# A change to a kernel

A Trainium2 kernel in raw Bass. Each change is traced through the code before it is run; then its result is given, and at the end why.

## The inputs

From the reference program:

~~~python
D_MODEL = 1024
BATCH = 1
SEQ = 256
DEPTH = 2
CHUNK = 64
Q_BLOCK = 128
A_HEADS = 8
A_HEAD_DIM = 64
A_WIDTH = A_HEADS * A_HEAD_DIM
IDX_HEADS = 8
IDX_DIM = 64
TOPK_MAX = 256
B_WIDTH = 512
B_GROUPS = 8
SHORT_CONV = 3
C_WIDTH = 512
POOL_WINDOWS = (2, 4, 8, 16)
C_GROUPS = len(POOL_WINDOWS)
C_GROUP_DIM = C_WIDTH // C_GROUPS
D_HEADS = 8
D_NOPE = 64
D_ROPE = 32
D_V = 64
Q_LORA = 384
KV_LORA = 256
ROPE_BASE = 10000.0
D_FF = 2816
FFN_CONV = 3
LN_EPS = 1e-5
RMS_EPS = 1e-6
DN_ALPHA = (2 * DEPTH) ** 0.25
DN_BETA = (8 * DEPTH) ** -0.25
NEG = -1e30
EVEN_SIZES = (A_WIDTH, A_WIDTH, A_WIDTH, IDX_HEADS * IDX_DIM, IDX_DIM, IDX_HEADS,
              B_WIDTH, B_WIDTH, B_WIDTH)
EVEN_IN = sum(EVEN_SIZES)
EVEN_OUT = A_WIDTH + B_WIDTH
ODD_SIZES = (C_WIDTH, Q_LORA, KV_LORA, D_ROPE)
ODD_IN = sum(ODD_SIZES)
ODD_OUT = C_WIDTH + D_HEADS * D_V
N_EVEN = (DEPTH + 1) // 2
N_ODD = DEPTH // 2
DEPTH_2 = 1
HEAD_DIM = 64
N_HEADS_SB = 8
N_HEADS_FOX = 8
N_HEADS_MOBA = 8
def setup_inputs(seed=0):
    out = dict(first_inputs(seed))
    for name, value in second_inputs(seed + 1).items():
        if name != "x":
            out[name + "_2"] = value
    return out
def setup_inputs(seed=0):
    import zlib
    import numpy as np
    out = dict(_drawn_inputs(seed))
    spreads = {}
    factors = {'ada_b': 3.943,
     'ln_mix_g': 3.239,
     'ln_mix_b': 2.726,
     'ln_ffn_g': 3.396,
     'ln_ffn_b': 3.044,
     'q_norm_g': 8.0,
     'w_uq': 3.067,
     'kv_norm_g': 8.0,
     'norm_mix_2': 4.403,
     'norm_mlp_2': 9.459,
     'norm_final_2': 7.376}
    for name, (base, spread) in spreads.items():
        noise = np.random.default_rng([zlib.crc32(name.encode()), seed]).standard_normal(out[name].shape)
        drawn = base * np.exp(spread * noise) if base else spread * noise
        out[name] = __import__('jax').numpy.asarray(drawn.astype(out[name].dtype))
    for name, factor in factors.items():
        out[name] = (out[name] * factor).astype(out[name].dtype)
    return out
~~~

## The kernel

This version passes the check below. Parts that the changes do not touch are left out, as marked.

~~~python
from contextlib import ExitStack
import numpy as np
import concourse.bass as bass
from concourse import mybir
ALU = mybir.AluOpType
ACT = mybir.ActivationFunctionType
AX = mybir.AxisListType
F32 = mybir.dt.float32
F32R = mybir.dt.float32r
P = 128
S = 256
TT = S // P
D = 1024
KD = D // P
# ... lines 15 to 18 left out
D_FF = 2816
# ... lines 20 to 38 left out
UC = 256
CHUNKW = KD * UC
AC = 512
MOD_BLOCKS = 6 * D // AC
CONST_AT = {}
def shape_constants():
# ... lines 45 to 53 left out
    parts = {
# ... lines 55 to 73 left out
DSA, MLA, FOX, MOBA = range(4)
ATT_SET = {DSA: 0, MLA: 0, FOX: 0, MOBA: 1}
def build(nc, W, consts, out):
    units = []
    def unit(name, src, c0, n, nkt):
        units.append(dict(name=name, width=nkt * n, n=n, nkt=nkt, src=src, c0=c0, kind="cols"))
        return len(units) - 1
    def slot(g):
        return CHUNKW // 2 * (g // 2 % 2) if units[g]["width"] <= CHUNKW // 2 and units[g]["name"] != "ffn2" else 0
# ... lines 83 to 91 left out
    G_QI = [unit("qi", ev_in, 1536 + UC * j, UC, KD) for j in range(2)]
    G_KI = unit("ki", ev_in, 1984, 192, KD)
    G_QKV = {DSA: [unit("qkv", ev_in, UC * j, UC, KD) for j in range(6)]}
# ... lines 95 to 97 left out
        units.append(dict(name="cx", width=CHUNKW, src=ev_in, c0=(2632 + P * b, 3144 + P * b), kind="pair"))
    G_BG = [unit("bg", ev_in, 2120 + UC * j, UC, KD) for j in range(2)]
    G_EO = [unit("ev_out", W["ev_w_out"][0], UC * j, UC, KD) for j in range(4)]
    def ffn_units(f, w_up, nb, half):
        g0 = len(units)
# ... lines 103 to 109 left out
    G_Z = [unit("z", od_in, 512, 256, KD), unit("z", od_in, 768, 256, KD), unit("z", od_in, 1024, 160, KD)]
# ... lines 111 to 113 left out
    def head_unit(name, src, h0, nh, c0, nc_, nkt):
        units.append(dict(name=name, width=nkt * nh * nc_, n=nh * nc_, nh=nh, hc=nc_, h0=h0, c0=c0, nkt=nkt,
                          src=src, kind="heads"))
# ... lines 117 to 123 left out
    G_F = unit("f", w2in, 3072, P, KD)
    G_QKV[FOX] = [unit("qkv", w2in, 1536 + UC * j, UC, KD) for j in range(6)]
    G_QKV[MOBA] = [unit("qkv", w2in, 3080 + UC * j, UC, KD) for j in range(6)]
# ... lines 127 to 136 left out
    FFN_NB = [NB_FF, NB_FF, NB_FF2]
# ... lines 138 to 197 left out
    with ctx:
        def sb(name, shape, dt=F32):
            return ctx.enter_context(nc.sbuf_tensor(name, shape, dt))
        def sem(name):
            return ctx.enter_context(nc.semaphore(name))
        raw = [sb(f"raw{i}", [P, CHUNKW]) for i in range(2)]
        uh = [sb(f"unit_hi{i}", [P, CHUNKW], F32R) for i in range(2)]
        ul = [sb(f"unit_lo{i}", [P, CHUNKW], F32R) for i in range(2)]
# ... lines 206 to 209 left out
        hh = sb("h_hi", [P, KD, S], F32R)
        hl = sb("h_lo", [P, KD, S], F32R)
        hf = sb("h_full", [P, KD, S])
# ... lines 213 to 302 left out
        f_t = [hf[0:8, i, :] for i in range(4)]
        bank = [ctx.enter_context(nc.psum_tensor(f"bank{i}", [P, 512], F32)) for i in range(8)]
        bank_full = [sem(f"bank_full{i}") for i in range(8)]
        bank_free = [sem(f"bank_free{i}") for i in range(8)]
        raw_in = [sem(f"raw_in{i}") for i in range(4)]
        rawd_in = [sem(f"rawd_in{i}") for i in range(2)]
        ada_in = [sem(f"ada_in{i}") for i in range(2)]
        mod_in = [sem(f"mod_in{i}") for i in range(2)]
        hi_up, lo_up, hi_dn, lo_dn = sem("hi_up"), sem("lo_up"), sem("hi_dn"), sem("lo_dn")
        down_done = sem("down_done")
        c_in, stage_in, const_in, x_in, ln_in, pw_in, out_done = (sem(n) for n in (
            "c_in", "stage_in", "const_in", "x_in", "ln_in", "pool_w_in", "out_done"))
        grow_in = [sem(f"gate_rows_in{i}") for i in range(2)]
        dve_chain, act_chain, pool_chain = sem("dve_chain"), sem("act_chain"), sem("pool_chain")
# ... lines 317 to 323 stand in the diff
        cg_ready, yb_hi = sem("cg_ready"), sem("yb_hi")
        tap_done, gate_done, silu_done, prod_done, act_hi, act_lo = (sem(n) for n in (
            "tap_done", "gate_done", "silu_done", "prod_done", "act_hi", "act_lo"))
        lat_sq, lat_norm, lat_hi, lat_lo = sem("lat_sq"), sem("lat_norm"), sem("lat_hi"), sem("lat_lo")
        pool_ready, pool_hi, pool_lo, rot_ready, pool_zero = (sem(n) for n in (
            "pool_ready", "pool_hi", "pool_lo", "rot_ready", "pool_zero"))
        pool_mixed, pool_scaled = sem("pool_mixed"), sem("pool_scaled")
        f_log, c_ready = sem("f_log"), sem("c_ready")
        z_ready, soft_log, w_ready = sem("z_ready"), sem("soft_log"), sem("w_ready")
        gate_ready, mix_ready, mix_hi = sem("gate_ready"), sem("mix_ready"), sem("mix_hi")
        ATT_N = {DSA: 0, MLA: 1, FOX: 2, MOBA: 3, "stick": 4}
        ATT_OUT = {DSA: (yh[:, 0:4, :], yl[:, 0:4, :]), MLA: (yh[:, 4:8, :], yl[:, 4:8, :]),
                   FOX: (o_h[1], o_l[1]), MOBA: (o_h[2], o_l[2]), "stick": (o_h[0], o_l[0])}
        def att_count(a, h):
            return HEADS * ATT_N[a] + h + 1
        def full(eng, name):
            b, _, k = turns[name]
            eng.wait_ge(bank_full[b], k)
            return bank[b]
        def evacuated(eng, name):
            b, k, _ = turns[name]
            eng.wait_ge(bank_free[b], k + 1)
        def free(name):
            return bank_free[turns[name][0]]
        def unit_full(eng, g):
            eng.wait_ge(bank_full[4 + g % 2], g // 2 + 1)
# ... lines 350 to 354 left out
        class Chain:
            def __init__(self, eng, semaphore):
                self.eng, self.sem, self.base, self.k = eng, semaphore, 0, 0
            def mark(self, ins):
                self.k += 1
                ins.then_inc(self.sem, 1)
                return self.k
            def need(self, k):
                self.eng.wait_ge(self.sem, self.base + k)
# ... lines 364 to 372 left out
        def halves(units_, counts):
            parts = iter([(g, part) for g in units_ for part in range(2)])
            return [[next(parts) for _ in range(n)] for n in counts]
        FILL = {DSA: [[(G_BG[0], 0), (G_BG[0], 1)], [(G_BG[1], 0)], [(G_BG[1], 1)], [], [], [], [], []],
                MLA: [[(None, 0), (None, 1)], [], [], [], [], [], [], []],
                FOX: halves(G_QKV[MOBA], (3, 1, 2, 1, 2, 1, 1, 1)), MOBA: halves(G_QKVS, (3, 1, 2, 1, 2, 1, 1, 1)),
                "stick": halves(G_GATE[:10], (3, 2, 3, 2, 3, 2, 3, 2))}
        DONE = {a: [[g for g, part in fill if part == 1] for fill in f] for a, f in FILL.items()}
# ... lines 381 to 401 left out
        def rows(a):
# ... lines 403 to 424 left out
        def _(sp_):
            def load_unit(g):
                u, s, at, landed = units[g], g % 2, slot(g), raw_in[landing(g)]
                if before(g) >= 0:
                    sp_.wait_ge(lo_up, before(g) + 1)
                if u["kind"] == "pair":
                    dst = raw[s][:, :].rearrange("p (t a n) -> p t a n", t=KD, a=2)
                    for a in range(2):
                        src = u["src"][:, u["c0"][a]:u["c0"][a] + P].rearrange("(t p) n -> p t n", p=P)
                        sp_.dma_start(dst[:, :, a, :], src).then_inc(landed, 16)
                elif u["kind"] == "heads":
                    nkt, n = u["nkt"], u["n"]
                    for t in range(nkt):
                        dst = raw[s][:, at + t * n:at + (t + 1) * n].rearrange("p (h c) -> p h c", h=u["nh"])
                        src = u["src"][t * P:(t + 1) * P, u["h0"]:u["h0"] + u["nh"], u["c0"]:u["c0"] + u["hc"]]
                        sp_.dma_start(dst, src).then_inc(landed, 16)
                else:
                    nkt, n = u["nkt"], u["n"]
                    dst = raw[s][:, at:at + nkt * n].rearrange("p (t n) -> p t n", t=nkt)
                    src = u["src"][:, u["c0"]:u["c0"] + n].rearrange("(t p) n -> p t n", p=P)
                    m = nkt // 2
                    for a, b in ((0, m), (m, nkt)):
                        sp_.dma_start(dst[:, a:b, :], src[:, a:b, :]).then_inc(landed, 16)
# ... lines 448 to 489 left out
            def load_up(f, b, i, k):
                g0 = FFN_G0[f]
                s, u = (g0 + k) % 2, units[g0]
                sp_.wait_ge(lo_up, b + (g0 - 1))
                if u["kind"] == "pair":
                    dst = raw[s][:, :].rearrange("p (t a n) -> p t a n", t=KD, a=2)
                    for a in range(2):
                        src = u["src"][:, bass.ds(b * P + a * D_FF, P)].rearrange("(t p) n -> p t n", p=P)
                        sp_.dma_start(dst[:, :, a, :], src).then_inc(raw_in[s], 16)
                else:
                    dst = raw[s][:, 0:KD * P].rearrange("p (t n) -> p t n", t=KD)
                    for a in range(2):
                        src = u["src"][a * 512:(a + 1) * 512, bass.ds(b * P, P)].rearrange("(t p) n -> p t n", p=P)
                        sp_.dma_start(dst[:, 4 * a:4 * a + 4, :], src).then_inc(raw_in[s], 16)
# ... lines 504 to 524 left out
            for g in G_Z[:2]:
                load_unit(g)
            load_ada(SUM_AFTER[1])
            for g in G_Z[2:] + G_U:
# ... lines 529 to 536 left out
            for g in range(G_F, FFN_G0[2]):
# ... lines 538 to 545 left out
        for g, u in enumerate(units):
            raw_loads[landing(g)] += 16 * (u["nkt"] if u["kind"] == "heads" else 2)
            raw_need.append(raw_loads[landing(g)])
        @block.gpsimd
        def _(pool):
            def lo_unit(g):
# ... lines 552 to 554 left out
                w = slice(slot(g), slot(g) + units[g]["width"])
                nc.gpsimd.tensor_tensor(ul[g % 2][:, w], raw[g % 2][:, w], uh[g % 2][:, w].bitcast(F32),
                                        ALU.subtract).then_inc(lo_up, 1)
            def lo_down(d):
                pool.wait_ge(hi_dn, d + 1)
                s = d % 2
                nc.gpsimd.tensor_tensor(down[:, s, 1, :], rawd[s][:, :], down[:, s, 0, :].bitcast(F32),
                                        ALU.subtract).then_inc(lo_dn, 1)
            def power(n, src, w, eps):
                pool.wait_ge(var_ready, n + 1)
                nc.gpsimd.tensor_scalar(rstd[:, 0:w], src, eps, None, ALU.add).then_inc(pool_chain, 1)
# ... lines 566 to 576 stand in the diff
                lo_down(d0)
                def body(i, k):
                    b = 2 * i + k
                    s = (g0 + k) % 2
                    pool.wait_ge(hi_up, b + (g0 + 3))
                    nc.gpsimd.tensor_tensor(ul[s][:, 0:w], raw[s][:, 0:w], uh[s][:, 0:w].bitcast(F32),
                                            ALU.subtract).then_inc(lo_up, 1)
# ... lines 584 to 589 left out
                lo_unit(g0 + nb)
                lo_down(d0 + nb - 1)
            nc.gpsimd.memset(half_neg, -0.5).then_inc(pool_chain, 1)
            for dst, src in STAGED:
                pool.dma_start(dst, src).then_inc(stage_in, 16)
# ... lines 595 to 608 left out
            lo_unit(G_Z[1])
            for g in range(G_Z[0] + 2, G_U[-1]):
                lo_unit(g)
            evacuated(pool, ("modr", 1, 0, 1))
# ... lines 613 to 616 left out
            for g in range(G_Z[-1] + 3, G_OO[-1] + 2):
# ... lines 618 to 623 left out
            lo_unit(G_F + 1)
            power(5, ssq, 2, D * RMS_EPS)
            h_low(4)
            for g in range(G_F + 2, G_WO[-1] + 2):
# ... lines 628 to 634 left out
        def _(act):
            link = Chain(act, act_chain)
            def hi_unit(g):
                if g >= NU:
                    return
                s, w = g % 2, slice(slot(g), slot(g) + units[g]["width"])
                act.wait_ge(raw_in[landing(g)], raw_need[g])
                if before(g) >= 0:
                    act.wait_ge(bank_full[4 + s], before(g) // 2 + 1)
                nc.scalar.activation(uh[s][:, w], raw[s][:, w], ACT.Copy).then_inc(hi_up, 1)
            def hi_down(d):
                s = d % 2
                act.wait_ge(rawd_in[s], 16 * (d // 2 + 1))
                if d >= 2:
                    act.wait_ge(down_done, d - 1)
# ... lines 650 to 676 stand in the diff
                                     ).then_inc(unit_free(g), 1)
                if then:
                    hi_unit(g + 2)
            def evac_qkv(g, a, j):
                evac(g, qT(a)[:, 2 * j:2 * j + 2, :] if j < 2 else kT(a)[:, 2 * j - 4:2 * j - 2, :] if j < 4
                     else vv(a)[:, :, UC * (j - 4):UC * (j - 3)], SCALE if j < 2 else 1.0)
# ... lines 683 to 692 left out
            def evac_pt(a, h):
# ... lines 694 to 696 left out
                nc.scalar.activation(PT[h % 2], b[:, 0:384], ACT.Copy).then_inc(free(("tr", a, h)), 1)
            def out_high(a, p):
                act.wait_ge(pv_done, att_count(a, 2 * p + 1))
                b = bank[turns["pv", a, p][0]]
                nc.scalar.activation(ATT_OUT[a][0][:, p, :], b[:, 0:256], ACT.Copy).then_inc(o_hi, 1)
# ... lines 702 to 720 left out
            def load_rows(a, *srcs):
                for i, src in enumerate(srcs):
                    act.dma_start(lnrow[:, i, :], src.partition_broadcast(P)).then_inc(ln_in, 16)
            def ffn(f, after_blocks=None):
                g0, d0, nb = FFN_G0[f], FFN_D0[f], FFN_NB[f]
                w = units[g0]["width"]
                half = units[g0]["kind"] == "pair"
                act0 = sum(FFN_NB[:f])
                hi_down(d0)
                def body(i, k, fixed):
                    b, s = 2 * i + k, (g0 + k) % 2
                    prod = bank[6][:, S * k:S * (k + 1)]
                    def act_high():
                        nc.scalar.activation(acth[k], prod, ACT.Copy).then_inc(act_hi, 1)
                    act.wait_ge(bank_full[4 + s], i + ((g0 + k) // 2 + 1))
# ... lines 736 to 741 left out
                    else:
                        nc.scalar.activation(fv[k], bank[4 + s][:, 0:256], ACT.Relu).then_inc(tap_done, 1)
                        act.wait_ge(bank_free[4 + s], i + ((g0 + k) // 2 + 1))
                        act_high()
                    last = fixed and b == nb - 1
# ... lines 747 to 750 left out
                    else:
                        act.wait_ge(raw_in[s], i * 32 + (raw_need[g0 + k] + 32))
                        nc.scalar.activation(uh[s][:, 0:w], raw[s][:, 0:w], ACT.Copy).then_inc(hi_up, 1)
# ... lines 754 to 770 left out
                    else:
                        act.wait_ge(rawd_in[1 - k], i * 16 + (16 * ((d0 + k + 1) // 2) + 16))
                        act.wait_ge(down_done, b + d0)
                        nc.scalar.activation(down[:, 1 - k, 0, :], rawd[1 - k][:, :], ACT.Copy).then_inc(hi_dn, 1)
# ... lines 775 to 786 left out
            for i, j in enumerate(MOD_PE):
# ... lines 788 to 790 left out
                nc.scalar.activation(accg[0:1, AC * j:AC * (j + 1)], bank[4 + i][0:1, :], ACT.Copy).then_inc(mod_row, 1)
# ... lines 792 to 796 left out
            nc.scalar.activation(wiT, b[64:72, 0:256], ACT.Copy, scale=IDX_SCALE).then_inc(wi_rows, 1)
            nc.scalar.activation(kiT[0:64, :], b[0:64, 0:256], ACT.Copy)
            nc.scalar.activation(kiT[64:128, :], b[64:128, 256:512], ACT.Copy).then_inc(unit_free(G_KI), 1)
            hi_unit(G_KI + 2)
            b = full(act, "wi")
            nc.scalar.activation(wi, b[:, 0:16], ACT.Copy).then_inc(free("wi"), 1)
# ... lines 803 to 809 left out
            def cg(i, g):
# ... lines 811 to 813 left out
                nc.scalar.activation(cgb[i % 2], b[:, 0:256], ACT.Copy).then_inc(cg_ready, 1)
# ... lines 815 to 837 left out
            for g in G_Z:
                n = units[g]["n"]
                b = unit_full(act, g)
                nc.scalar.activation(zrow[:, :, at:at + n], b[:, 0:2 * n].rearrange("p (t n) -> p t n", t=TT),
                                     ACT.Copy).then_inc(unit_free(g), 1)
# ... lines 843 to 858 left out
            for i, (k0, k1) in enumerate(((0, 2), (2, 4), (4, 5))):
                evacuated(act, f"latT{i}")
                n = k1 - k0
                nc.scalar.activation(lat_h[:, k0:k1, :], lat_f[:, 512 * (i % 2):512 * (i % 2) + 256 * n]
                                     .rearrange("p (k t) -> p k t", k=n), ACT.Copy).then_inc(lat_hi, 1)
# ... lines 864 to 872 left out
            nc.scalar.activation(krT, b[:, 0:256], ACT.Copy).then_inc(free("krT"), 1)
            b = full(act, "qrT")
            nc.scalar.activation(qrT, b[:, :].rearrange("p (k t) -> p k t", k=2), ACT.Copy, scale=SCALE_MLA
                                 ).then_inc(free("qrT"), 1)
            nc.scalar.activation(table_scratch, cond[:, 0:1], ACT.Exp)
            def mla_filler(i):
# ... lines 879 to 881 left out
                nc.scalar.activation(yh[:, 2 * i:2 * i + 2, :], lat_f[:, 512 * i:512 * i + 512]
                                     .rearrange("p (k t) -> p k t", k=2), ACT.Copy).then_inc(pool_hi, 1)
# ... lines 884 to 899 left out
            for j, g in enumerate(G_QKV[FOX]):
                evac_qkv(g, 0, j)
            attention(FOX, lambda g: evac_qkv(g, 1, g - G_QKV[MOBA][0]))
# ... lines 903 to 905 left out
            for p in range(PAIRS):
# ... lines 907 to 914 left out
                for h in (2 * p, 2 * p + 1):
                    evacuated(act, ("sfx", h))
# ... lines 917 to 927 left out
            for c in range(4):
# ... lines 929 to 936 left out
                nc.scalar.activation(hh[:, 2 * c:2 * c + 2, :], bank[4 + g % 2][:, :].rearrange("p (k t) -> p k t", k=2),
                                     ACT.Copy).then_inc(mix_hi, 1)
# ... lines 939 to 944 left out
        def _(pe):
            def begin(name):
                b, k, _ = turns[name]
# ... lines 948 to 950 left out
            def done(ins, name):
                ins.then_inc(bank_full[turns[name][0]], 1)
            def product(o, sh, sl, mh, ml, first, last):
                nc.tensor.matmul(o, sh, mh, start=first, stop=False)
                nc.tensor.matmul(o, sh, ml, start=False, stop=False)
                return nc.tensor.matmul(o, sl, mh, start=False, stop=last)
            def unit_begin(g):
                pe.wait_ge(hi_up, g + 1)
# ... lines 959 to 965 stand in the diff
                for i, c in enumerate(blocks):
                    if part not in (None, i):
# ... lines 968 to 994 stand in the diff
                for tt in range(TT):
                    if part not in (None, tt):
# ... lines 997 to 1016 stand in the diff
                                             start=False, stop=i == len(order) - 1)
                if part != 0:
                    mm.then_inc(bank_full[4 + s], 1)
# ... lines 1020 to 1029 stand in the diff
                    if ready is not None:
                        pe.wait_ge(row_ready, ready + tt)
                    for kt in range(KD):
                        c = S * (kt % 2) + P * tt
                        mm = nc.tensor.transpose(o[kt // 2][:, c:c + P], src[:, tt, P * kt:P * (kt + 1)], ident)
                        if tt == 1 and kt % 2 == 1:
                            done(mm, ("ht", n, kt // 2))
            def mod_columns(layer, parts, first=True, js=range(16)):
                name = ("modc", layer, parts[0])
                o = begin(name) if first else bank[turns[name][0]]
                for i, part in enumerate(parts):
                    for j in js:
                        block = 6 * part + j // 4
                        k = P
                        if (layer, part) == (0, 0) and block in MOD_PE:
                            k = 1
                            pe.wait_ge(mod_row, MOD_PE.index(block) + 1)
                        elif j % 4 == 0:
# ... lines 1048 to 1074 left out
            def scores(a, p):
# ... lines 1076 to 1079 left out
                for tt, (c0, n) in enumerate(((0, P), (P, S))):
                    for i in range(2):
                        r = slice(DH * i, DH * (i + 1))
# ... lines 1083 to 1110 left out
            def attention(a, filler, v_units):
                scores(a, 0)
                scores(a, 1)
                for p in range(PAIRS):
                    for g, part in FILL[a][2 * p]:
                        filler(g, part)
                    for h in (2 * p, 2 * p + 1):
                        transpose_p(a, h)
                    for g, part in FILL[a][2 * p + 1]:
                        filler(g, part)
                    for g in v_units if p == 0 else ():
                        unit_evacuated(pe, g)
                    for h in (2 * p, 2 * p + 1):
                        evacuated(pe, ("tr", a, h))
                    weighted(a, p, PT, ATT_SET[a])
                    if p + 2 < PAIRS:
                        scores(a, p + 2)
            def out_split(a):
                for p in (2, 3):
                    evacuated(pe, ("pv", a, p))
            def ffn(f):
# ... lines 1132 to 1154 stand in the diff
                    pe.wait_ge(lo_dn, b + (d0 + 1))
                    pe.wait_ge(act_lo, b + (act0 + 1))
                    for tt in range(TT):
                        for half in range(2):
                            if first:
                                begin(("acc", f, 2 * tt + half))
                            t, c = slice(P * tt, P * (tt + 1)), slice(512 * half, 512 * (half + 1))
                            mm = product(bank[2 * tt + half][:, :], acth[k][:, t], actl[k][:, t],
                                         down[:, k, 0, c], down[:, k, 1, c], first, last)
# ... lines 1164 to 1171 stand in the diff
                    downward(i - 1, 1, False, False)
                    up(i, 1)
                    downward(i, 0, False, False)
                if f < 2:
                    late_rows(f)
                downward(nb // 2 - 1, 1, False, True)
# ... lines 1178 to 1181 left out
            evacuated(pe, "cond")
# ... lines 1183 to 1185 left out
            o = begin("stage")
            for i, n in enumerate((PCOLS, P, P, 72)):
                mm = nc.tensor.transpose(o[:, P * i:P * i + n], stage[i][0:n, :], ident[0:n, 0:n])
            done(mm, "stage")
            pe.wait_ge(x_in, 16)
            transpose_rows(0, x)
# ... lines 1192 to 1199 stand in the diff
            for tt in range(TT):
                mm = nc.tensor.transpose(o[:, 8 * tt:8 * tt + 8], wiT[:, P * tt:P * (tt + 1)], ident[64:72, 64:72])
            done(mm, "wi")
            for g in (G_QI[1], G_KI):
                unit_evacuated(pe, g)
            for p in range(PAIRS):
                heads = (2 * p, 2 * p + 1)
                o = [begin(("idx", h)) for h in heads]
                for tt, (c0, n) in enumerate(((0, P), (P, S))):
                    for i, h in enumerate(heads):
                        r = slice(DH * i, DH * (i + 1))
# ... lines 1211 to 1214 left out
                unit_cols(G_QKV[DSA][p], hh, hl)
            for g in G_QKV[DSA][4:6]:
                unit_rows(g, hh, hl)
            for g in G_CX:
                unit_cols(g, hh, hl)
            for g in G_QKV[DSA][2:4]:
                unit_evacuated(pe, g)
            pe.wait_ge(const_in, 16)
            attention(DSA, lambda g, part: unit_cols(g, hh, hl, part=part), G_QKV[DSA][4:6])
            mod_rows(0, 0)
            def even_ready(kt):
# ... lines 1226 to 1228 left out
                b, k, _ = turns["pv", DSA, kt]
                return bank_free[b], k + 1
            for g in G_EO:
                if g == G_EO[-1]:
                    mod_columns(0, (1,), js=range(8))
                unit_rows(g, yh, yl, order=(4, 5, 6, 7, 0, 1, 2, 3), ready=even_ready)
            mod_columns(0, (1,), first=False, js=range(8, 16))
            keep_warm(2)
            transpose_rows(1, x, 1)
            ffn(0)
            pe.wait_ge(ada_acc, MOD_FFN + NB_FF)
# ... lines 1240 to 1247 stand in the diff
            for i, (k0, k1) in enumerate(((0, 2), (2, 4), (4, 5))):
                o = begin(f"latT{i}")
                for kt in range(k0, k1):
                    for tt in range(TT):
                        c = S * (kt - k0) + P * tt
                        mm = nc.tensor.transpose(o[:, c:c + P], latn[:, tt, P * kt:P * (kt + 1)], ident)
                done(mm, f"latT{i}")
            unit_cols(G_U[1], hh, hl)
            pe.wait_ge(lat_lo, 3)
            for g in G_QN:
                unit_cols(g, lat_h[:, 0:3, :], lat_l[:, 0:3, :])
            unit_rows(G_QR, lat_h[:, 0:3, :], lat_l[:, 0:3, :])
            for g in G_KN:
                unit_cols(g, lat_h[:, 3:5, :], lat_l[:, 3:5, :])
            for g in G_VV:
                unit_rows(g, lat_h[:, 3:5, :], lat_l[:, 3:5, :])
# ... lines 1264 to 1268 left out
            def pool_mix(g, part):
                i = part
# ... lines 1271 to 1284 left out
            evacuated(pe, "krT")
            keep_warm(1)
            evacuated(pe, "qrT")
# ... lines 1288 to 1290 left out
            def odd_ready(kt):
                if kt < 4:
                    return pool_lo, kt // 2 + 1
                b, k, _ = turns["pv", MLA, kt - 4]
                return bank_free[b], k + 1
            for g in G_OO:
                unit_rows(g, yh, yl, ready=odd_ready)
            mod_columns(1, (1,))
            keep_warm(2)
            transpose_rows(3, x, 5)
# ... lines 1301 to 1308 stand in the diff
                    unit_rows(g, hh, hl)
            pe.wait_ge(c_ready, 1)
            o = begin("ccol")
            for tt in range(TT):
                mm = nc.tensor.transpose(o[:, 8 * tt:8 * tt + 8], f_t[1][:, P * tt:P * (tt + 1)], ident[0:8, 0:8])
            done(mm, "ccol")
            def projection(units_):
                return lambda g, part: (unit_cols if g < units_[4] else unit_rows)(g, hh, hl, part=part)
            for g in G_QKV[FOX][2:4]:
                unit_evacuated(pe, g)
            attention(FOX, projection(G_QKV[MOBA]), G_QKV[FOX][4:6])
            for g in G_QKV[MOBA][2:4]:
                unit_evacuated(pe, g)
            attention(MOBA, projection(G_QKVS), G_QKV[MOBA][4:6])
            for g in G_QKVS[2:4]:
                unit_evacuated(pe, g)
            def logits(p):
# ... lines 1326 to 1328 left out
                for c0, t, n in ((0, 0, S), (S, P, P)):
                    for i in range(2):
                        r = slice(DH * i, DH * (i + 1))
# ... lines 1332 to 1335 left out
            for p in range(PAIRS):
                for g, part in FILL["stick"][2 * p]:
                    unit_cols(g, hh, hl, part=part)
                for h in (2 * p, 2 * p + 1):
                    o, t = begin(("sfx", h)), sp[h % 2]
                    evacuated(pe, ("z", h))
# ... lines 1342 to 1347 left out
                for g, part in FILL["stick"][2 * p + 1]:
                    unit_cols(g, hh, hl, part=part)
# ... lines 1350 to 1353 left out
            for g in G_GATE[10:]:
                unit_cols(g, hh, hl)
            out_split(MOBA)
            for c in range(4):
                for n in BRANCHES:
                    if (c, n) == (0, 0):
                        out_split("stick")
                    unit_cols(G_LIFT[c, n], o_h[n], o_l[n])
# ... lines 1362 to 1371 left out
        def _(dve):
            link = Chain(dve, dve_chain)
            V = nc.vector
            def modulation_add(s, kt, q, acc, out_):
                w, dst = ada[s][:, AC * q:AC * (q + 1)], out_ if kt == KD - 1 else acc
                if kt == 0:
                    return V.tensor_scalar(dst, w, cond[:, 0:1], None, ALU.mult)
                return V.scalar_tensor_tensor(dst, w, cond[:, kt:kt + 1], acc, ALU.mult, ALU.add)
# ... lines 1380 to 1390 left out
            def mod_columns(layer, parts, norm=None):
                name = ("modc", layer, parts[0])
                o = full(dve, name)
                for i, part in enumerate(parts):
                    sh, sc = (modT[:, layer, 16 * part + 8 * k:16 * part + 8 * k + 8] for k in range(2))
                    link(V.scalar_tensor_tensor(sc, o[:, 16 * i + 8:16 * i + 16], 1.0, sc, ALU.add, ALU.add))
                    ins = V.tensor_tensor(sh, o[:, 16 * i:16 * i + 8], sh, ALU.add)
                    if part != parts[-1] or norm:
# ... lines 1399 to 1405 left out
                ins.then_inc(free(name), 1)
                evacuated(dve, name)
            def mod_rows(layer, w):
                dve.wait_ge(grow_in[layer], 32 if layer == 0 else 16 * (1 + w))
                for half in range(2):
                    name = ("modr", layer, w, half)
                    o, c = full(dve, name), slice(512 * half, 512 * (half + 1))
                    V.scalar_tensor_tensor(grow[:, w, c], o[:, :], 1.0, grow[:, w, c], ALU.add, ALU.add
                                           ).then_inc(free(name), 1)
                for half in range(2):
                    evacuated(dve, ("modr", layer, w, half))
            def h_columns(n, scale, shift):
                def whole(q):
                    o = full(dve, ("ht", n, q))
                    for i in range(2):
                        kt = 2 * q + i
                        dst, src = hf[:, kt, :], o[:, S * i:S * (i + 1)]
                        if shift is None:
                            ins = V.tensor_scalar(dst, src, scale[:, kt:kt + 1], None, ALU.mult)
                        else:
                            ins = V.tensor_scalar(dst, src, scale[:, kt:kt + 1], shift[:, kt:kt + 1], ALU.mult, ALU.add)
# ... lines 1427 to 1441 stand in the diff
                link(V.bn_aggr(mv[:, tt, :], bnst[:, tt, 0:6 * chunks]))
            def layer_norm(n, rows):
                dve.wait_ge(ln_in, 32 * (rows + 1))
                dve.wait_ge(var_ready, n + 1)
                for tt in range(TT):
# ... lines 1447 to 1456 left out
                dve.wait_ge(row_ready, 2 * (rows + 1))
            def normalize_rows(n, rows):
# ... lines 1459 to 1462 left out
                dve.wait_ge(row_ready, 2 * (rows + 1))
            def restore_rows(n, rows, passes=range(4)):
                for i in passes:
                    if i == 0:
                        dve.wait_ge(ln_in, 32 * (rows + 1))
                        for q in range(4):
                            full(dve, ("ht", n, q))
                    tt, shift = i % 2, i // 2
                    if shift:
                        dve.wait_ge(x_scaled, TT * X_READY.index(rows) + tt + 1)
                    V.tensor_tensor(x[:, tt, :], x[:, tt, :], lnrow[:, shift, :], (ALU.mult, ALU.add)[shift]
                                    ).then_inc((x_scaled, x_ready)[shift], 1)
                if passes[-1] == 3:
                    dve.wait_ge(x_ready, TT * (X_READY.index(rows) + 1))
# ... lines 1477 to 1486 left out
            def soft(a, h):
                o = full(dve, ("score", a, h))
                marks = []
                for tt, (c0, n) in enumerate(((0, P), (P, S))):
# ... lines 1491 to 1495 left out
                    elif a == MOBA:
                        ins = V.scalar_tensor_tensor(ps, table("dist_causal"), -SLOPES[h], ps, ALU.mult, ALU.add)
                    elif a == FOX:
# ... lines 1499 to 1506 left out
            def normalize(a, h):
# ... lines 1508 to 1513 left out
                V.tensor_scalar(t[:, P:P + S], o[:, P:P + S], srec[:, h, 1:2], None, ALU.mult
                                ).then_inc(free(("score", a, h)), 1)
            def out_low(a, p):
                dve.wait_ge(o_hi, 4 * ATT_N[a] + p + 1)
                hi, lo = ATT_OUT[a]
                V.tensor_tensor(lo[:, p, :], bank[turns["pv", a, p][0]][:, 0:S], hi[:, p, :].bitcast(F32), ALU.subtract
                                ).then_inc(free(("pv", a, p)), 1)
# ... lines 1521 to 1557 left out
            def ffn(f, after_block=None):
                g0, d0, nb = FFN_G0[f], FFN_D0[f], FFN_NB[f]
# ... lines 1560 to 1562 left out
                def body(i, k, mod):
# ... lines 1564 to 1576 left out
                    if half:
# ... lines 1578 to 1588 left out
                        dve.wait_ge(bank_free[4 + s], i + ((g0 + k) // 2 + 1))
# ... lines 1590 to 1628 left out
                for j, (tt, i) in enumerate(chunks):
                    c, o = slice(512 * i, 512 * (i + 1)), bank[j]
                    if f < 2:
                        after = gated(j + 1) if j < 3 else None
                        link.need(mark)
                        V.scalar_tensor_tensor(x[:, tt, c], x[:, tt, c], ALPHA, o[:, :], ALU.mult, ALU.add
                                               ).then_inc(free(("acc", f, j)), 1)
                        mark = after
                    else:
# ... lines 1638 to 1641 left out
                        V.tensor_tensor(x[:, tt, c], x[:, tt, c], o[:, :], ALU.add).then_inc(free(("acc", f, j)), 1)
# ... lines 1643 to 1654 left out
            V.tensor_tensor(cond, bank[turns["cond"][0]][:, 0:KD], cond, ALU.mult).then_inc(free("cond"), 1)
# ... lines 1656 to 1664 left out
            V.tensor_copy(cols[:, 448:512], o[:, 3 * P + 8:3 * P + 72]).then_inc(free("stage"), 1)
# ... lines 1666 to 1672 left out
            for h in range(HEADS):
# ... lines 1674 to 1683 left out
                ins.then_inc(free(("idx", h)), 1)
# ... lines 1685 to 1744 left out
            def lat_columns(i, k0, k1):
# ... lines 1746 to 1752 left out
                ins.then_inc(free(f"latT{i}"), 1)
# ... lines 1754 to 1786 left out
            for gi, win in enumerate(WINDOWS):
                src, w, n = upad[:, gi, :], 1, 0
                while w < win:
                    dst = pp[n % 2]
                    link(V.tensor_tensor(dst[:, PAD:PAD + S], src[:, PAD:PAD + S], src[:, PAD - w:PAD + S - w], ALU.add))
                    src, w, n = dst, 2 * w, n + 1
# ... lines 1793 to 1834 left out
            V.tensor_scalar(f_t[0], o[0:8, 0:S], bfor, None, ALU.add).then_inc(unit_free(G_F), 1)
# ... lines 1836 to 1840 left out
            V.tensor_scalar(ccol, o[:, 0:16].rearrange("p (t h) -> p t h", t=TT), -1.0, None, ALU.mult).then_inc(free("ccol"), 1)
# ... lines 1842 to 1844 left out
            for p in range(PAIRS):
# ... lines 1846 to 1851 left out
                for h in heads:
# ... lines 1853 to 1855 left out
                    V.scalar_tensor_tensor(sp[h % 2], zm[h % 2], 0.0, bank[turns["z", h][0]][:, 0:384], ALU.max, ALU.add
                                           ).then_inc(free(("z", h)), 1)
                for h in heads:
# ... lines 1859 to 1861 left out
                    V.tensor_tensor(wT[h % 2], zm[h % 2], o[:, 0:384], ALU.subtract).then_inc(free(("sfx", h)), 1)
# ... lines 1863 to 1912 left out
~~~

## The check

Each version is built for the chip and then run in the instruction-level simulator with its race detector on. The run must end, and the outputs must be finite and agree with the reference within bounds. A version can fail by a data race, a semaphore race, a deadlock, NaN or inf, wrong values, a read of memory that it has not written, or a refusal by the build. The simulator fills memory that was never written with NaN and refuses most reads of bytes that still belong to an earlier tile.

## Change 1, to the kernel above

~~~diff
--- before.py
+++ after.py
@@ -317,7 +317,7 @@
         cond_exp, ada_acc = sem("cond_exp"), sem("ada_acc")
         mod_done, mod_row, gate_rows = sem("mod_done"), sem("mod_row"), sem("gate_rows")
         row_ready, h_hi, x_scaled, x_ready = (sem(n) for n in ("row_ready", "h_hi", "x_scaled", "x_ready"))
-        h_lo = [sem("h_lo_even"), sem("h_lo_odd")]
+        h_lo_pool, h_lo_dve = sem("h_lo_pool"), sem("h_lo_dve")
         var_ready, rstd_ready = sem("var_ready"), sem("rstd_ready")
         idx_relu, wi_rows, bg_ready = sem("idx_relu"), sem("wi_rows"), sem("bg_ready")
         max_ready, exp_done, pv_done, o_hi = (sem(n) for n in ("max_ready", "exp_done", "pv_done", "o_hi"))
@@ -566,11 +566,12 @@
                 pool.wait_ge(pool_chain, n + 2)
                 nc.gpsimd.tensor_tensor(rstd[:, 0:w], rstd[:, 0:w], half_neg[:, 0:w], ALU.pow).then_inc(rstd_ready, 1)
             def h_low(n):
-                for q in (0, 2):
-                    pool.wait_ge(h_hi, 4 * n + q + 1)
+                for q in range(3):
+                    evacuated(pool, ("ht", n, q))
+                    pool.wait_ge(h_hi, KD * n + 2 * q + 2)
                     k = slice(2 * q, 2 * q + 2)
                     nc.gpsimd.tensor_tensor(hl[:, k, :], hf[:, k, :], hh[:, k, :].bitcast(F32), ALU.subtract
-                                            ).then_inc(h_lo[0], 1)
+                                            ).then_inc(h_lo_pool, 1)
             def ffn(f):
                 g0, d0, nb = FFN_G0[f], FFN_D0[f], FFN_NB[f]
                 w = units[g0]["width"]
@@ -650,27 +651,17 @@
                 nc.scalar.activation(down[:, s, 0, :], rawd[s][:, :], ACT.Copy).then_inc(hi_dn, 1)
             def h_high(n, columns, scale, shift):
                 evacuated(act, columns)
-                def whole(q):
+                for q in range(4):
                     o = full(act, ("ht", n, q))
                     for i in range(2):
                         kt = 2 * q + i
-                        dst, src = hf[:, kt, :], o[:, S * i:S * (i + 1)]
+                        dst, src = hh[:, kt, :], o[:, S * i:S * (i + 1)]
                         if shift is None:
                             ins = nc.scalar.activation(dst, src, ACT.Copy, scale=scale[:, kt:kt + 1])
                         else:
                             ins = nc.scalar.activation(dst, src, ACT.Identity, scale=scale[:, kt:kt + 1],
                                                        bias=shift[:, kt:kt + 1])
-                    ins.then_inc(free(("ht", n, q)), 1)
-                def high(q):
-                    evacuated(act, ("ht", n, q))
-                    k = slice(2 * q, 2 * q + 2)
-                    nc.scalar.activation(hh[:, k, :], hf[:, k, :], ACT.Copy).then_inc(h_hi, 1)
-                whole(1)
-                high(0)
-                high(1)
-                whole(3)
-                high(2)
-                high(3)
+                        ins.then_inc(h_hi, 1)
             def evac(g, dst, scale=1.0, then=True):
                 b = unit_full(act, g)
                 nc.scalar.activation(dst, b[:, :].rearrange("p (k t) -> p k t", k=2), ACT.Copy, scale=scale
@@ -959,7 +950,7 @@
                 if g >= 2:
                     pe.wait_ge(bank_free[4 + g % 2], g // 2)
                 return bank[4 + g % 2]
-            def unit_cols(g, mh, ml, blocks=(0, P), ready=None, part=None, high=None):
+            def unit_cols(g, mh, ml, blocks=(0, P), ready=None, part=None):
                 o = bank[4 + g % 2] if part else unit_begin(g)
                 s, n = g % 2, units[g].get("n", UC)
                 nkt = units[g].get("nkt", KD)
@@ -968,27 +959,22 @@
                         continue
                     for kt in range(nkt):
                         if ready and i == 0:
-                            pe.wait_ge(*(high or ready)(kt))
+                            pe.wait_ge(*ready(kt))
                         a = slice(slot(g) + kt * n + c, slot(g) + kt * n + c + P)
                         if i == 0:
                             nc.tensor.matmul(o[:, 0:S], uh[s][:, a], mh[:, kt, :], start=kt == 0, stop=False)
-                            if not high:
-                                nc.tensor.matmul(o[:, 0:S], uh[s][:, a], ml[:, kt, :], start=False, stop=False)
+                            nc.tensor.matmul(o[:, 0:S], uh[s][:, a], ml[:, kt, :], start=False, stop=False)
                         else:
                             mm = product(o[:, S * i:S * (i + 1)], uh[s][:, a], ul[s][:, a], mh[:, kt, :], ml[:, kt, :],
                                          kt == 0, kt == nkt - 1)
                     if i == 0:
-                        for kt in range(nkt if high else 0):
-                            pe.wait_ge(*ready(kt))
-                            a = slice(slot(g) + kt * n + c, slot(g) + kt * n + c + P)
-                            nc.tensor.matmul(o[:, 0:S], uh[s][:, a], ml[:, kt, :], start=False, stop=False)
                         pe.wait_ge(lo_up, g + 1)
                         for kt in range(nkt):
                             a = slice(slot(g) + kt * n + c, slot(g) + kt * n + c + P)
                             mm = nc.tensor.matmul(o[:, 0:S], ul[s][:, a], mh[:, kt, :], start=False, stop=kt == nkt - 1)
                 if part != 0:
                     mm.then_inc(bank_full[4 + s], 1)
-            def unit_rows(g, sth, stl, ready=None, order=None, part=None, high=None):
+            def unit_rows(g, sth, stl, ready=None, order=None, part=None):
                 o = bank[4 + g % 2] if part else unit_begin(g)
                 s, n = g % 2, units[g].get("n", UC)
                 order = order or range(units[g].get("nkt", KD))
@@ -997,20 +983,15 @@
                         continue
                     for i, kt in enumerate(order):
                         if ready and tt == 0:
-                            pe.wait_ge(*(high or ready)(kt))
+                            pe.wait_ge(*ready(kt))
                         a, t = slice(slot(g) + kt * n, slot(g) + kt * n + n), slice(P * tt, P * (tt + 1))
                         c, last = o[:, n * tt:n * (tt + 1)], i == len(order) - 1
                         if tt == 0:
                             nc.tensor.matmul(c, sth[:, kt, t], uh[s][:, a], start=i == 0, stop=False)
-                            if not high:
-                                nc.tensor.matmul(c, stl[:, kt, t], uh[s][:, a], start=False, stop=False)
+                            nc.tensor.matmul(c, stl[:, kt, t], uh[s][:, a], start=False, stop=False)
                         else:
                             mm = product(c, sth[:, kt, t], stl[:, kt, t], uh[s][:, a], ul[s][:, a], i == 0, last)
                     if tt == 0:
-                        for kt in order if high else ():
-                            pe.wait_ge(*ready(kt))
-                            nc.tensor.matmul(c, stl[:, kt, t], uh[s][:, slot(g) + kt * n:slot(g) + kt * n + n],
-                                             start=False, stop=False)
                         pe.wait_ge(lo_up, g + 1)
                         for i, kt in enumerate(order):
                             nc.tensor.matmul(c, sth[:, kt, t], ul[s][:, slot(g) + kt * n:slot(g) + kt * n + n],
@@ -1020,10 +1001,56 @@
             def keep_warm(n):
                 for _ in range(n):
                     nc.tensor.matmul(bank[6][:, :], ident, cst[:, 0:512], start=True, stop=True)
-            def h_ready(n):
-                return lambda kt: (h_lo[kt // 2 % 2], 2 * n + kt // 4 + 1)
-            def h_high_ready(n):
-                return lambda kt: (h_hi, 4 * n + kt // 2 + 1)
+            def h_low_ready(n, kt):
+                q = kt // 2
+                if n == 0:
+                    pe.wait_ge(h_lo_dve, q + 1)
+                elif q < 3:
+                    pe.wait_ge(h_lo_pool, 3 * (n - 1) + q + 1)
+                else:
+                    pe.wait_ge(h_lo_dve, 4 + n)
+            def first_units(n, gs, rows=False, low_last=False):
+                parts = []
+                for g in gs:
+                    o, w = unit_begin(g), units[g].get("n", UC)
+                    for i in range(TT if rows else w // P):
+                        parts.append((g, o[:, w * i:w * (i + 1)] if rows else o[:, S * i:S * (i + 1)], w, i))
+                if not low_last:
+                    for g in gs:
+                        pe.wait_ge(lo_up, g + 1)
+                def multiply(part, kt, weight, h, start=False, stop=False):
+                    g, o, w, i = part
+                    a = slot(g) + kt * w
+                    if rows:
+                        return nc.tensor.matmul(o, h[:, kt, P * i:P * (i + 1)], weight[g % 2][:, a:a + w], start=start, stop=stop)
+                    return nc.tensor.matmul(o, weight[g % 2][:, a + P * i:a + P * (i + 1)], h[:, kt, :], start=start, stop=stop)
+                def final(part, mm):
+                    g, _, w, i = part
+                    if i == (TT if rows else w // P) - 1:
+                        mm.then_inc(bank_full[4 + g % 2], 1)
+                def ends(part):
+                    return part[3] == (TT if rows else part[2] // P) - 1
+                for kt in range(KD):
+                    pe.wait_ge(h_hi, KD * n + kt + 1)
+                    for part in parts:
+                        multiply(part, kt, uh, hh, start=kt == 0 and part[3] == 0)
+                        if not low_last:
+                            multiply(part, kt, ul, hh)
+                for kt in range(KD):
+                    h_low_ready(n, kt)
+                    for part in parts:
+                        last = kt == KD - 1 and not low_last
+                        mm = multiply(part, kt, uh, hl, stop=last and ends(part))
+                        if last:
+                            final(part, mm)
+                if low_last:
+                    for g in gs:
+                        pe.wait_ge(lo_up, g + 1)
+                    for kt in range(KD):
+                        for part in parts:
+                            mm = multiply(part, kt, ul, hh, stop=kt == KD - 1 and ends(part))
+                            if kt == KD - 1:
+                                final(part, mm)
             def transpose_rows(n, src, ready=None):
                 o = [begin(("ht", n, q)) for q in range(4)]
                 for tt in range(TT):
@@ -1132,23 +1159,14 @@
                 g0, d0, nb = FFN_G0[f], FFN_D0[f], FFN_NB[f]
                 n = units[g0].get("n", UC)
                 act0 = sum(FFN_NB[:f])
-                def up(i, k, ready=None, high=None):
+                def up(i, k):
                     b, s = 2 * i + k, (g0 + k) % 2
                     pe.wait_ge(lo_up, b + (g0 + 1))
                     pe.wait_ge(bank_free[4 + s], i + (g0 + k) // 2)
                     for j, c in enumerate(range(0, n, P)):
                         for kt in range(KD):
                             a, o = slice(kt * n + c, kt * n + c + P), bank[4 + s][:, S * j:S * (j + 1)]
-                            if ready and j == 0:
-                                pe.wait_ge(*high(kt))
-                                nc.tensor.matmul(o, uh[s][:, a], hh[:, kt, :], start=kt == 0, stop=False)
-                                nc.tensor.matmul(o, ul[s][:, a], hh[:, kt, :], start=False, stop=False)
-                            else:
-                                mm = product(o, uh[s][:, a], ul[s][:, a], hh[:, kt, :], hl[:, kt, :], kt == 0, kt == KD - 1)
-                        for kt in range(KD if ready and j == 0 else 0):
-                            pe.wait_ge(*ready(kt))
-                            mm = nc.tensor.matmul(o, uh[s][:, kt * n + c:kt * n + c + P], hl[:, kt, :],
-                                                  start=False, stop=kt == KD - 1)
+                            mm = product(o, uh[s][:, a], ul[s][:, a], hh[:, kt, :], hl[:, kt, :], kt == 0, kt == KD - 1)
                     mm.then_inc(bank_full[4 + s], 1)
                 def downward(i, k, first, last):
                     b = 2 * i + k
@@ -1164,8 +1182,11 @@
                             if last and (tt, half) != (1, 1):
                                 done(mm, ("acc", f, 2 * tt + half))
                     mm.then_inc(down_done, 1)
-                up(0, 0, ready=h_ready((1, 3, 5)[f]), high=h_high_ready((1, 3, 5)[f]))
-                up(0, 1)
+                if f < 2:
+                    first_units((1, 3)[f], [g0])
+                    up(0, 1)
+                else:
+                    first_units(5, [g0, g0 + 1])
                 downward(0, 0, True, False)
                 with pe.Fori(1, nb // 2) as i:
                     up(i, 0)
@@ -1192,8 +1213,8 @@
             mod_columns(0, (0,), js=[0, 1, 2, 3, 8, 9, 10, 11])
             mod_half(3)
             mod_columns(0, (0,), first=False, js=[4, 5, 6, 7, 12, 13, 14, 15])
-            for g in G_QI:
-                unit_cols(g, hh, hl, ready=h_ready(0), high=h_high_ready(0))
+            first_units(0, G_QI[:1], low_last=True)
+            unit_cols(G_QI[1], hh, hl)
             unit_cols(G_KI, hh, hl, blocks=(64, 0))
             pe.wait_ge(wi_rows, 1)
             o = begin("wi")
@@ -1240,8 +1261,9 @@
             mod_columns(1, (0,))
             keep_warm(8)
             transpose_rows(2, x, 3)
-            for g in G_Z:
-                unit_rows(g, hh, hl, ready=h_ready(2), high=h_high_ready(2))
+            first_units(2, G_Z[:1], rows=True)
+            for g in G_Z[1:]:
+                unit_rows(g, hh, hl)
             mod_rows(1, 0)
             unit_cols(G_U[0], hh, hl)
             pe.wait_ge(lat_norm, 1)
@@ -1301,8 +1323,10 @@
             ffn(1)
             keep_warm(16)
             transpose_rows(4, xn, 9)
-            unit_cols(G_F, hh, hl, blocks=(0,), ready=h_ready(4), high=h_high_ready(4))
+            first_units(4, [G_F, G_QKV[FOX][0]])
             for j, g in enumerate(G_QKV[FOX]):
+                if j == 0:
+                    continue
                 if j < 4:
                     unit_cols(g, hh, hl)
                 else:
@@ -1427,15 +1451,14 @@
                         if i == 0:
                             link.mark(ins)
                     ins.then_inc(free(("ht", n, q)), 1)
-                def low(q):
-                    dve.wait_ge(h_hi, 4 * n + q + 1)
+                for q in range(4):
+                    whole(q)
+                for q in range(4) if n == 0 else (3,):
+                    evacuated(dve, ("ht", n, q))
+                    dve.wait_ge(h_hi, KD * n + 2 * q + 2)
                     k = slice(2 * q, 2 * q + 2)
                     V.tensor_tensor(hl[:, k, :], hf[:, k, :], hh[:, k, :].bitcast(F32), ALU.subtract
-                                    ).then_inc(h_lo[q % 2], 1)
-                for q in (0, 2):
-                    whole(q)
-                for q in (0, 1, 2, 3) if n == 0 else (1, 3):
-                    low(q)
+                                    ).then_inc(h_lo_dve, 1)
             def chunk_statistics(tt, i, n):
                 return V.bn_stats(bnst[:, tt, 6 * i:6 * i + 6], x[:, tt, n * i:n * (i + 1)])
             def aggregate(tt, chunks):
~~~

### Trace

1. The hunks, in order.
- Semaphores: the pair `h_lo` becomes `h_lo_pool` and `h_lo_dve`.
- GpSimd `h_low`: q = 0, 1, 2 instead of 0, 2. It adds `evacuated(pool, ("ht", n, q))`, waits for `h_hi` ≥ 8n+2q+2, and writes `hl`.
- ScalarE `h_high`: reads all four `("ht", n, q)` banks and writes `hh` directly. It increments `h_hi` once per kt, no longer writes `hf`, and no longer frees banks.
- PE `unit_cols`, `unit_rows`: the `high` argument and its deferred low pass are removed.
- PE: new `h_low_ready` and `first_units`, using banks 4 and 5, `h_hi`, `lo_up` and `bank_full`.
- PE ffn `up`: the ready and high waits are removed. The ffn start and the `G_QI`, `G_Z` and `G_F` sites call `first_units`, and `G_QKV[FOX][0]` is skipped in its loop.
- VectorE `h_columns`: `whole(q)` for all four q. It writes `hl` for q = 0..3 when n = 0, otherwise for q = 3 only.

2. Who reads each ht bank before the change. VectorE runs `whole(0)` and `whole(2)`. ScalarE runs `whole(1)` and `whole(3)`. Each bank has one reader, and that reader increments its `free`. ScalarE's `high(q)` reads only SBUF `hf`, after `evacuated`.

3. Who reads each ht bank after the change.
- PE: `done(mm, ("ht", n, kt // 2))` increments `bank_full[b]` at tt = 1 and kt = 1, 3, 5, 7.
- ScalarE: `evacuated(act, columns)`, then `o = full(act, ("ht", n, q))`, then two activations reading `o[:, 0:256]` and `o[:, 256:512]` on all 128 partitions.
- VectorE: `o = full(dve, ("ht", n, q))`, then two `tensor_scalar` reading the same two ranges.
Both engines wait for the same value k of the same `bank_full[b]`.

4. Does anything separate the two readers of one bank? ScalarE's loop holds only `full`. `evacuated(act, ("ht", n, q))` went out with the removed `high`. The wait on `columns` precedes the loop and names a turn that VectorE frees before `h_columns`. VectorE's `whole` holds `full`, `link.mark(ins)` and the free. Its `h_hi` wait sits after all four `whole` calls. So for n = 0, q = 0, both engines are released by the transposes' increment and read bank `("ht",0,0)` with no order between them. The same holds for q = 1, 2, 3 and every n up to 5. The Trainium skill, "PSUM — Partial Sum Buffer", states that two engines on one bank × quadrant at once collide, a ScalarE read against a VectorE read included, and that readers can get wrong data. Finding: an unordered PSUM bank conflict, present on every schedule.

5. Is the bank released before ScalarE has read it? `bank_free` is now incremented once per turn by VectorE alone: four increments per n, as before, so the counts of `turns` stay valid. That increment says nothing of ScalarE's reads. PE itself waits in `first_units` for `h_hi` ≥ 8n+kt+1 up to 8n+8, which covers all eight ScalarE reads. PE writes after that point are ordered. The writes inside `first_units` go to banks 4 and 5. Which banks the ht turns occupy is left out, so that overlap is not judged.

6. `h_hi` counts. There are eight increments per n.
- n = 0: kt = 0 gives 1 and kt = 7 gives 8.
- n = 2: 17..24. n = 5: 41..48.
- PE waits `KD * n + kt + 1`: n = 2, kt = 3 needs 20, which is the increment of `hh[:, 3, :]`.
- The low writers wait `KD * n + 2 * q + 2`: n = 1, q = 2 needs 14, the increment of kt = 5.
All increments come from one engine and match the waits.

7. `h_lo_dve` counts. n = 0 gives 1..4, and PE waits q+1. n = 1 gives 5, and PE waits 4+1 = 5. n = 5 gives 9, and PE waits 9. These agree.

8. `h_lo_pool` counts. There are three increments per call, and PE waits 3(n−1)+q+1: n = 1 needs 1..3, n = 4 needs 10..12, n = 5 needs 13..15. This fits one call for each n = 1..5. The old arithmetic agrees: for n = 0 VectorE supplied `h_lo[0]` values 1 and 2, and 2n+1 = 3 began n = 1. Only `h_low(4)` is printed among the call sites.

9. Are `hf` and `hh` written before the subtraction? GpSimd waits `evacuated(pool, ("ht", n, q))`, met by VectorE's second write of `hf` for that q, and `h_hi` for `hh`. VectorE's own low step waits `evacuated(dve, ...)` on the same increment. GpSimd operands are all SBUF, which is legal. ScalarE writing the float32r `hh` from PSUM with `ACT.Identity` is a new form with an SBUF output, and no printed rule forbids it. A last-bit difference between the two engines' results lands in `hl` = `hf` − `hh`, so the sum stays `hf`.

10. Accumulation in `first_units(0, G_QI[:1], low_last=True)`. Here w = 256, with parts i = 0 (columns 0:256) and i = 1 (256:512) in one bank. `start=kt == 0 and part[3] == 0` sets the flag only on the first matmul. It clears the written bits of the whole bank, so part 1's first matmul overwrites and later ones add. The PSUM page names this idiom as valid for disjoint columns. Each part gets uh·hh, uh·hl and ul·hh, the same three terms as `product`. `final` increments `bank_full` once, on i = 1.

11. Two-unit calls. In `first_units(4, [G_F, G_QKV[FOX][0]])` the units are consecutive, so the banks differ. `G_F` has w = 128 and one part, and the second unit has two. Each has one start and one `bank_full` increment. PE now needs `lo_up` ≥ G_F+2 before any product. GpSimd runs `lo_unit(G_F + 1)` before `power(5, ...)` and `h_low(4)`, so that wait is not behind work from PE's products. For ffn 2, `lo_unit(g0+1)` relative to `h_low(5)` is left out, as is ScalarE's placement of `hi_unit`. No cycle is shown by the printed lines.

12. Waits removed from `up` and from later `G_QI` and `G_Z` units. Each is preceded on PE by a `first_units` call that has waited for all of `hh` and `hl` of that n. Those reads remain covered.

13. Weighing. The counts, accumulation flags and SBUF orderings close. Step 4 does not: ScalarE and VectorE read the same ht bank with no semaphore between them, first at n = 0, ahead of every multi-unit call where an unseen deadlock could arise. This is certain on every schedule. The version is forecast to fail with a data race in the form of a PSUM bank conflict.

Verdict before the run: it fails with a data race (chance of passing: 17 in 100).

### Result

The version failed with a data race.

~~~text
PsumBankConflict: PSUM bank conflict (core 0): DVE READ(bank0) and the earlier Activation READ(bank0) both use PSUM bank 0, partitions 0-31, and nothing orders them: the earlier instruction is Activation instruction #5 and engine DVE is only synchronized with Activation instructions through #4.
Prior Instruction I-939 : ACT Activation wait:S[bank_full0]>=1 out=[dt.float32r@h_hi_set:[[2048, 128], [1, 256]]] in=[dt.float32@bank0_set:[[512, 128], [1, 256]], dt.float32@cols_set+37:[[512, 128], [1, 1]], dt.float32@cols_set+45:[[512, 128], [1, 1]], 0] func=ActivationFunctionType.Identity  update:S[h_hi]++1
Current Instruction I-7737 : DVE TensorScalarPtr wait:S[bank_full0]>=1 out=[dt.float32@h_full_set:[[2048, 128], [1, 256]]] in=[dt.float32@bank0_set:[[512, 128], [1, 256]], dt.float32@cols_set+45:[[512, 128], [1, 1]], dt.float32@cols_set+37:[[512, 128], [1, 1]]] op0=AluOpType.mult reverse0=False op1=AluOpType.add reverse1=False apply_transpose=False is_tensor_scalar_addr=False is_scalar_tensor_tensor=False is_tensor_tensor_scan=False negate_second_output=False  update:S[dve_chain]++1
~~~

## Trying a fix

Step 4 found this fault: Activation #5 is `h_high`'s read of bank 0, I-7737 is `whole(0)`'s, and both wait only for `bank_full0` >= 1. Each VectorE read must follow both ScalarE reads of its bank, `h_hi` >= 8n+2q+2. One wait in `whole` covers every q and n.

~~~diff
--- before.py
+++ after.py
@@ -1441,4 +1441,5 @@
             def h_columns(n, scale, shift):
                 def whole(q):
+                    dve.wait_ge(h_hi, KD * n + 2 * q + 2)
                     o = full(dve, ("ht", n, q))
                     for i in range(2):
~~~

ScalarE finishes both reads of a bank before VectorE starts, and VectorE's later `bank_free` increment then covers both readers. `h_high` waits only for `columns` and `bank_full`, so no cycle appears, and `h_columns` already waited for `h_hi` later. No count changes. The remaining risk is a fault hidden behind this one: the new `first_units` start and stop flags, or the left-out placement of unit splits for the two-unit calls. Chance of passing: 82 in 100.

The patched version passed the check.

The run confirms that the wait in `whole` orders the two readers of each bank, that no cycle arises, and that the start and stop flags of `first_units` are accepted; the patched version was not run on a chip. The patch cures the fault. It gives up VectorE reading a bank ahead of ScalarE, though the two may still work on different banks. The later `h_hi` wait in `h_columns`, for the same values, is now redundant.

## Why change 1 failed

The rule that decides the case is in the Trainium skill, "PSUM — Partial Sum Buffer": two engines on one bank × quadrant at once collide, read against read included. In the passing kernel `whole(0)` and `whole(2)` ran on VectorE and `whole(1)` and `whole(3)` on ScalarE, so each bank had one reader.

A run on a chip would be at risk too: by that page, readers that overlap in time raise status 1004 and mostly get wrong data (not run here).

The trace in hindsight. Step 4 decided it. Step 5 left the assignment of the ht banks open; the message shows bank 0 for the first of them. Steps 5, 8 and 11 rested on left-out lines (bank assignment, `h_low` call sites, unit placement). The patched version leaves those lines and `first_units` unchanged and passes in the simulator, so the counts of steps 6 to 8 and the two-unit waits hold there. The trace named no second fault, and none appeared.

To carry over. When a change gives a PSUM bank a second reading engine, check that a wait orders the two engines' reads wherever they share a bank × quadrant, either directly on the other's completion increment or through a chain of waits. A shared wait on the producer's semaphore alone leaves the two reads unordered, and they collide when they overlap in time.
